# A change to a kernel

A Trainium2 kernel in raw Bass. Each change is traced through the code before it is run; then its result is given, and at the end why.

## The inputs

From the reference program:

~~~python
D_MODEL = 1024
BATCH = 1
SEQ = 1024
DEPTH = 1
DEC_BATCH = 8
DEC_SEQ = 8
PAST_LEN = 8192
PAGE_SIZE = 128
N_Q_HEADS = 8
N_KV_HEADS = 2
HEAD_DIM = 64
GQA_GROUP = N_Q_HEADS // N_KV_HEADS
ATT_WIDTH = N_Q_HEADS * HEAD_DIM
KV_WIDTH = N_KV_HEADS * HEAD_DIM
WINDOW = 128
ROPE_THETA = 500000.0
ROT_DIM = HEAD_DIM // 4
POOL_WINDOWS = (2, 4, 8, 16)
POOL_GROUPS = 4
POOL_WIDTH = D_MODEL - ATT_WIDTH
POOL_GROUP_DIM = POOL_WIDTH // POOL_GROUPS
POOL_STATE = 15
MIX_WIDTH = ATT_WIDTH + POOL_WIDTH
IN_WIDTH = ATT_WIDTH + 2 * KV_WIDTH + POOL_WIDTH
N_EXPERTS = 64
TOP_K = 8
N_EXPERT_GROUPS = 8
TOPK_GROUPS = 4
D_EXPERT = 256
D_SHARED = 256
ROUTED_SCALE = 2.5
EXPERT_BLOCK = 128
PLE_DIM = 256
EPS = 1e-6
kernel_name = 'hymba_swa_sink_pool_moe_ple_step'
_drawn_inputs = setup_inputs
def setup_inputs(seed: int = 0) -> dict:
    key = jax.random.key(seed)
    ks = jax.random.split(key, 32)
    def nrm(k, shape, scale):
        return jax.random.normal(k, shape, jnp.float32) * scale
    win = min(WINDOW, PAST_LEN)
    L = DEPTH
    return {
        'x_prompt': nrm(ks[0], (BATCH, SEQ, D_MODEL), 1.0),
        'x_sample': nrm(ks[1], (DEC_BATCH, DEC_SEQ, D_MODEL), 1.0),
        'cache_k': nrm(ks[2], (L, DEC_BATCH, win, N_KV_HEADS, HEAD_DIM), 1.0),
        'cache_v': nrm(ks[3], (L, DEC_BATCH, win, N_KV_HEADS, HEAD_DIM), 1.0),
        'state_pool': nrm(ks[4], (L, DEC_BATCH, POOL_STATE, POOL_WIDTH), 1.0),
        'p_prompt': nrm(ks[5], (L, BATCH, SEQ, PLE_DIM), 1.0),
        'p_sample': nrm(ks[6], (L, DEC_BATCH, DEC_SEQ, PLE_DIM), 1.0),
        'g_mix': 1.0 + nrm(ks[7], (L, D_MODEL), 0.02),
        'w_in': nrm(ks[8], (L, D_MODEL, IN_WIDTH), D_MODEL ** -0.5),
        'attn_sinks': nrm(ks[9], (L, N_Q_HEADS), 1.0),
        'w_pool': nrm(ks[10], (L, POOL_GROUPS, POOL_GROUP_DIM, POOL_GROUP_DIM), POOL_GROUP_DIM ** -0.5),
        'pool_scale': 1.0 + nrm(ks[11], (L, POOL_WIDTH), 0.1),
        'g_att_out': 1.0 + nrm(ks[12], (L, ATT_WIDTH), 0.02),
        'g_pool_out': 1.0 + nrm(ks[13], (L, POOL_WIDTH), 0.02),
        'w_out': nrm(ks[14], (L, MIX_WIDTH, D_MODEL), MIX_WIDTH ** -0.5),
        'g_ffn': 1.0 + nrm(ks[15], (L, D_MODEL), 0.02),
        'w_router': nrm(ks[16], (L, D_MODEL, N_EXPERTS), D_MODEL ** -0.5),
        'router_bias': nrm(ks[17], (L, N_EXPERTS), 0.01),
        'w_exp_gate': nrm(ks[18], (L, N_EXPERTS, D_MODEL, D_EXPERT), D_MODEL ** -0.5),
        'w_exp_up': nrm(ks[19], (L, N_EXPERTS, D_MODEL, D_EXPERT), D_MODEL ** -0.5),
        'w_exp_down': nrm(ks[20], (L, N_EXPERTS, D_EXPERT, D_MODEL), D_EXPERT ** -0.5),
        'w_sh_gate': nrm(ks[21], (L, D_MODEL, D_SHARED), D_MODEL ** -0.5),
        'w_sh_up': nrm(ks[22], (L, D_MODEL, D_SHARED), D_MODEL ** -0.5),
        'w_sh_down': nrm(ks[23], (L, D_SHARED, D_MODEL), D_SHARED ** -0.5),
        'g_ple': 1.0 + nrm(ks[24], (L, D_MODEL), 0.02),
        'w_ple_gate': nrm(ks[25], (L, D_MODEL, D_MODEL), D_MODEL ** -0.5),
        'w_ple_proj': nrm(ks[26], (L, PLE_DIM, D_MODEL), PLE_DIM ** -0.5),
        'g_final': 1.0 + nrm(ks[27], (D_MODEL,), 0.02),
    }
def setup_inputs(seed=0):
    import zlib
    import numpy as np
    out = dict(_drawn_inputs(seed))
    spreads = {}
    factors = {'g_ple': 154.406, 'g_final': 30.096}
    for name, (base, spread) in spreads.items():
        noise = np.random.default_rng([zlib.crc32(name.encode()), seed]).standard_normal(out[name].shape)
        drawn = base * np.exp(spread * noise) if base else spread * noise
        out[name] = jnp.asarray(drawn.astype(out[name].dtype))
    for name, factor in factors.items():
        out[name] = (out[name] * factor).astype(out[name].dtype)
    return out
~~~

## The kernel

This version passes the check below. Parts that the changes do not touch are left out, as marked.

~~~python
from contextlib import ExitStack
import numpy as np
import concourse.bass as bass
from concourse import mybir
F32 = mybir.dt.float32
F32R = mybir.dt.float32r
BF16 = mybir.dt.bfloat16
I32 = mybir.dt.int32
U32 = mybir.dt.uint32
ALU = mybir.AluOpType
ACT = mybir.ActivationFunctionType
AX = mybir.AxisListType
P = 128
D = 1024
SEQ = 1024
PROMPT_TILES = SEQ // P
SEQS = 8
STEPS = 8
NS = SEQS * STEPS
TILES = PROMPT_TILES + 1
SAMPLE = PROMPT_TILES
PAST = 8192
HEADS, KV_HEADS, HD = 8, 2, 64
GROUP = HEADS // KV_HEADS
ATT = HEADS * HD
KV = KV_HEADS * HD
POOL = D - ATT
IN_W = ATT + 2 * KV + POOL
K0, V0, U0 = ATT, ATT + KV, ATT + 2 * KV
WINDOW = 128
HALF = HD // 8
THETA = 500000.0
POOL_WINDOWS = (2, 4, 8, 16)
PG = len(POOL_WINDOWS)
PREFIX = 15
KC = D // P
E = 64
EG = 8
TOP = 8
TOP_GROUPS = 4
FE = 256
FC = FE // P
ROUTED_SCALE = 2.5
PLE = 256
EPS = 1e-6
SCALE = HD ** -0.5
NEG = -1e30
CAP = 212
ROUNDS = -(-(SEQ + NS) // CAP)
BLK = (P, CAP - P)
OVER_ROW = E * CAP
SPARE_ROW = OVER_ROW + (SEQ + NS) * TOP
Y_ROWS = SPARE_ROW + CAP
def after(eng, sem, value):
    if not (isinstance(value, int) and value <= 0):
        eng.wait_ge(sem, value)
def pool_after(pool, passed, sem, value):
    after(pool, sem, value)
    pool.sem_inc(passed, 1)
class Chain:
    def __init__(self, eng, sem):
        self.eng, self.sem, self.n = eng, sem, 0
    def did(self, ins):
        ins.then_inc(self.sem, 1)
        self.n += 1
    def wait(self):
        self.eng.wait_ge(self.sem, self.n)
    def clear(self):
        self.wait()
        self.eng.sem_clear(self.sem)
        self.n = 0
def rstd(own, pool, dst, src, width, half, ready):
    own.did(pool.tensor_scalar(dst, src, 1.0 / width, EPS, ALU.mult, ALU.add))
    own.wait()
    pool.tensor_tensor(dst, dst, half, ALU.pow).then_inc(ready, 1)
def build(nc, a, o, c):
    rows_dram = nc.dram_tensor("rows_dram", (TILES * P, D), F32, kind="Internal").ap()
    y_dram = nc.dram_tensor("y_dram", (Y_ROWS, D), F32, kind="Internal").ap()
    o_dram = nc.dram_tensor("o_dram", (4, P, HD), F32, kind="Internal").ap()
    with ExitStack() as ctx:
        def sb(name, shape, dt=F32):
            return ctx.enter_context(nc.sbuf_tensor(name, shape, dt))
        keep = dict(
            resid=sb("resid", [P, TILES, D]),
            ident=sb("ident", [P, P]),
            raw_g=sb("raw_g", [P, KC, FE]), raw_u=sb("raw_u", [P, KC, FE]), raw_d=sb("raw_d", [P, FC, D]),
            place=sb("place", [P, E + 2, TILES]),
            w8=sb("w8", [P, TILES, TOP]),
            slots=sb("slots", [P, TILES * TOP], I32),
            rounds=sb("rounds", [1, 1], I32),
            y_row=sb("y_row", [1, ROUNDS * E], I32),
            **{n: ctx.enter_context(nc.semaphore(n)) for n in ("g_ld", "u_ld", "d_ld", "passed")},
        )
        mixer(nc, a, o, c, keep, o_dram)
        router(nc, a, c, keep, rows_dram, y_dram)
        experts(nc, a, c, keep, rows_dram, y_dram)
        output(nc, a, o, keep, y_dram)
def mixer(nc, a, o, c, keep, o_dram):
    resid, ident = keep["resid"], keep["ident"]
    with ExitStack() as ctx:
        def sb(name, shape, dt=F32):
            return ctx.enter_context(nc.sbuf_tensor(name, shape, dt))
        def sem(name):
            return ctx.enter_context(nc.semaphore(name))
        w_in = sb("w_in", [P, KC, IN_W])
        w_out = sb("w_out", [P, KC, D])
        w_pool = sb("w_pool", [P, PG, P])
        g_mix = sb("g_mix", [P, D])
        g_mid = sb("g_mid", [P, D])
        p_scale = sb("p_scale", [P, POOL])
        sink = sb("sink", [P, HEADS])
        sink_s = sb("sink_s", [P, KV_HEADS])
        pick = sb("pick", [P, KV_HEADS, HEADS])
        picked = sb("picked", [P, KV_HEADS, HEADS])
        rope = sb("rope", [P, TILES, 2, HALF])
        amask = sb("amask", [P, 2, 2 * P])
        smask = sb("smask", [P, 2, P + NS])
        pmat = sb("pmat", [P, 3, PG, P])
        row = sb("row", [P, D])
        colT = sb("colT", [P, KC, P])
        z = sb("z", [P, IN_W])
        rt = sb("rt", [P, 4, HEADS + KV_HEADS, HALF])
        qT = sb("qT", [P, GROUP, P])
        kT = sb("kT", [P, 2 * P])
        v_prev = sb("v_prev", [P, KV])
        u_prev = sb("u_prev", [P, POOL])
        prob = sb("prob", [P, HEADS, 2 * P])
        probT = sb("probT", [P, HEADS, 2, P])
        dT = sb("dT", [P, PG, P])
        mix = sb("mix", [P, D])
        junk = sb("junk", [P, D], BF16)
        o_s = sb("o_s", [P, 4, HD])
        st = sb("st", [P, 8])
        half = sb("half", [P, 2])
        mx = sb("mx", [P, HEADS])
        m8 = sb("m8", [P, 3, HEADS])
        den = sb("den", [P, HEADS])
        rden = sb("rden", [P, HEADS])
        late = keep["raw_d"][:].rearrange("p f d -> p (f d)")
        vc = late[:, 0:SEQS * KV].rearrange("p (b k) -> p b k", b=SEQS)
        ustate = late[0:SEQS * PREFIX, 1024:1024 + POOL]
# ... lines 142 to 148 left out
        X = [ctx.enter_context(nc.psum_tensor(f"X{i}", [P, 512], F32)) for i in range(2)]
        Z = [ctx.enter_context(nc.psum_tensor(f"Z{i}", [P, 512], F32)) for i in range(2)]
        S = [ctx.enter_context(nc.psum_tensor(f"S{i}", [P, 512], F32)) for i in range(4)]
# ... lines 152 to 163 left out
        NCONST = 13
# ... lines 165 to 223 left out
        def _(pool):
            pool.memset(resid[NS:P, SAMPLE, :], 0.0).then_inc(zeroed, 1)
            pool.wait_ge(zeroed, 1)
            pool.memset(ident[:], 0.0).then_inc(ident_set, 1)
            pool.wait_ge(ident_set, 1)
            pool.affine_select(out=ident[:], in_=ident[:], compare_op=ALU.not_equal, fill=1.0, base=0,
                               pattern=[[-1, P]], channel_multiplier=1).then_inc(ident_set, 1)
            pool.memset(kT[:, 0:P], 0.0).then_inc(zeroed, 1)
            pool.memset(v_prev[:], 0.0).then_inc(zeroed, 1)
            pool.memset(u_prev[:], 0.0).then_inc(zeroed, 1)
            pool.memset(half[:], -0.5).then_inc(zeroed, 1)
            pool.wait_ge(zeroed, 5)
            own = Chain(pool, pool_own)
            def norms(t, n):
                pool_after(pool, keep["passed"], sumsq, t + 1)
                rstd(own, pool, st[0:n, 1:2], st[0:n, 0:1], D, half[0:n, 0:1], rstd_ready)
                pool_after(pool, keep["passed"], mix_sq, 2 * t + 2)
                rstd(own, pool, st[0:n, 4:6], st[0:n, 2:4], ATT, half[0:n, :], rstd_ready)
                own.clear()
            def keep_previous(t):
                pool_after(pool, keep["passed"], o_done, t + 1)
                pool.tensor_copy(kT[:, 0:P], kT[:, P:2 * P]).then_inc(prev_copied, 1)
                pool.tensor_copy(v_prev[:], z[:, V0:U0]).then_inc(prev_copied, 1)
                pool.tensor_copy(u_prev[:], z[:, U0:IN_W]).then_inc(prev_copied, 1)
            norms(0, P)
            keep_previous(0)
            with pool.Fori(1, PROMPT_TILES) as t:
                norms(t, P)
                keep_previous(t)
            norms(SAMPLE, NS)
        @block.tensor
        def _(pe):
            def transposes(t, n, ready, bank_free, done):
                pe.wait_ge(ready, t + 1)
                after(pe, bank_free, 2 * t)
                for b in range(2):
                    for k in range(4):
                        ins = pe.transpose(X[b][:, k * n:(k + 1) * n], row[0:n, (4 * b + k) * P:(4 * b + k + 1) * P],
                                           ident[0:n, 0:n])
                    ins.then_inc(done, 1)
# ... lines 264 to 384 left out
            def square_sum(t, n, src):
                act.activation(junk[0:n, :], src, ACT.Square, accum_out=st[0:n, 0:1]).then_inc(sumsq, 1)
            def col_copy(t, n, tr, ev):
                act.wait_ge(tr, 2 * t + 1)
                act.activation(colT[:, 0:4, 0:n], X[0][:, 0:4 * n].rearrange("p (k q) -> p k q", k=4),
                               ACT.Copy).then_inc(ev, 1)
# ... lines 391 to 400 left out
            def k_copy(t, n):
                act.wait_ge(qk_tr, t + 1)
                act.activation(kT[:, P:P + n], X[1][:, 0:n], ACT.Copy).then_inc(qk_ev, 1)
# ... lines 404 to 506 left out
            def pool_scale(t, n):
                dve.wait_ge(y_done, t + 1)
                dve.tensor_tensor(mix[0:n, ATT:D], X[0][0:n, :], p_scale[0:n, :], ALU.mult).then_inc(mix_raw, 1)
# ... lines 510 to 599 left out
def router(nc, a, c, keep, rows_dram, y_dram):
    resid, ident, place, w8, slots, rounds, y_row = (
        keep[n] for n in ("resid", "ident", "place", "w8", "slots", "rounds", "y_row"))
    LAST = TILES - 1
    with ExitStack() as ctx:
        def sb(name, shape, dt=F32):
            return ctx.enter_context(nc.sbuf_tensor(name, shape, dt))
        def sem(name):
            return ctx.enter_context(nc.semaphore(name))
# ... lines 609 to 641 left out
        prod = sb("prod", [P, TOP, E])
        maskf = sb("maskf", [P, E])
        maskb = sb("maskb", [P, E], BF16)
        sofar = sb("sofar", [P, E], BF16)
        pe_pos = sb("pe_pos", [P, E])
        sel8 = sb("sel8", [P, TOP])
        sums = sb("sums", [P, 2])
        tmp = sb("tmp", [P, 2, TILES * TOP])
        top = sb("top", [1, 2])
        cnt = sb("cnt", [1, 6, E])
        one_f = sb("one_f", [1, P])
        shift = sb("shift", [P, E])
        X = [ctx.enter_context(nc.psum_tensor(f"RX{i}", [P, 512], F32)) for i in range(2)]
        R, G, U, C = (ctx.enter_context(nc.psum_tensor(n, [P, 512], F32)) for n in ("RR", "RG", "RU", "RC"))
        Y = [ctx.enter_context(nc.psum_tensor(f"RY{i}", [P, 512], F32)) for i in range(2)]
        w_ld, sumsq, row_ready, row_st, x_tr, x_ev, r_done, g_done, u_done, e_ready, s_ready, h_ready, y_done = (
            sem(n) for n in ("w_ld2", "sumsq2", "row_ready", "row_st", "x_tr2", "x_ev2", "r_done", "g_done", "u_done",
                             "e_ready", "s_ready", "h_ready2", "y_done2"))
        y_added, mask_ready, placed, consts, count_done = (
            sem(n) for n in ("y_added", "mask_ready", "placed", "consts2", "count_done"))
        shift_ready, rounds_known, cleared = sem("shift_ready"), sem("rounds_known"), sem("cleared")
        dve_own, pool_own, rstd_ready = sem("dve_own_router"), sem("pool_own_router"), sem("rstd_ready2")
        block = ctx.enter_context(nc.Block())
        @block.sync
        def _(sp):
            for dst, src in ((g_ffn[:], a["g_ffn"][0:1, :].broadcast_to([P, D])),
                             (w_r[:], a["w_router"][0].rearrange("(p k) e -> p k e", k=KC)),
                             (s_gate[:], a["w_sh_gate"][0].rearrange("(p k) f -> p k f", k=KC)),
                             (s_up[:], a["w_sh_up"][0].rearrange("(p k) f -> p k f", k=KC)),
                             (s_down[:], a["w_sh_down"][0].rearrange("(f p) d -> p f d", p=P)),
                             (bias[:], a["router_bias"][0:1, :].broadcast_to([P, E])),
                             (tri_f[:], c["tri"]), (iota_e[:], c["iota_e"]), (valid[:], c["valid"])):
                sp.dma_start(dst, src).then_inc(w_ld, 16)
            sp.dma_start(keep["raw_d"][:], a["w_exp_down"][0, 0].rearrange("(f p) d -> p f d", p=P)).then_inc(
                keep["d_ld"], 16)
            with sp.Fori(0, TILES) as t:
                at = sp.snap(t * P)
                sp.wait_ge(row_ready, t + 1)
                sp.dma_start(rows_dram[bass.ds(at, P)], row[:]).then_inc(row_st, 16)
            sp.wait_ge(row_st, 16 * TILES)
            sp.wait_ge(rounds_known, 1)
            n_rounds = sp.value_load(rounds[0:1, 0:1], min_val=1, max_val=ROUNDS)
            with sp.If(n_rounds > 1):
                whole = (Y_ROWS - OVER_ROW) // P
                with sp.Fori(0, whole) as i:
                    at = sp.snap(i * P + OVER_ROW)
                    sp.dma_start(y_dram[bass.ds(at, P)], zero[:]).then_inc(cleared, 16)
                rest = Y_ROWS - OVER_ROW - whole * P
                sp.dma_start(y_dram[Y_ROWS - rest:Y_ROWS], zero[0:rest, :]).then_inc(cleared, 16)
                sp.wait_ge(cleared, 16 * whole + 16)
        @block.gpsimd
        def _(pool):
            pool.memset(ones[:], 1.0).then_inc(consts, 1)
            pool.memset(sofar[:], 0.0).then_inc(consts, 1)
            pool.memset(place[:, E:E + 2, :], 0.0).then_inc(consts, 1)
            pool.memset(half[:], -0.5).then_inc(consts, 1)
            pool.memset(zero[:], 0.0).then_inc(consts, 1)
            pool.wait_ge(consts, 5)
            own = Chain(pool, pool_own)
            with pool.Fori(0, TILES) as t:
                pool_after(pool, keep["passed"], sumsq, t + 1)
                rstd(own, pool, st[:, 2:3], st[:, 0:1], D, half[:], rstd_ready)
                own.clear()
        @block.tensor
        def _(pe):
            def tile(t):
                pe.wait_ge(row_ready, t + 1)
                after(pe, x_ev, 2 * t)
                for b in range(2):
                    for k in range(4):
                        ins = pe.transpose(X[b][:, k * P:(k + 1) * P], row[:, (4 * b + k) * P:(4 * b + k + 1) * P],
                                           ident[:])
                    ins.then_inc(x_tr, 1)
                pe.wait_ge(x_ev, 2 * t + 2)
                after(pe, s_ready, t)
                for k in range(KC):
                    ins = pe.matmul(R[:, 0:E], colT[:, k, :], w_r[:, k, :], start=(k == 0), stop=(k == KC - 1))
                ins.then_inc(r_done, 1)
                after(pe, h_ready, t)
                for bank, w, done in ((G, s_gate, g_done), (U, s_up, u_done)):
                    for f in range(FC):
                        for k in range(KC):
                            ins = pe.matmul(bank[:, f * P:(f + 1) * P], w[:, k, f * P:(f + 1) * P], colT[:, k, :],
                                            start=(k == 0), stop=(k == KC - 1))
                    ins.then_inc(done, 1)
                pe.wait_ge(mask_ready, t + 1)
                after(pe, placed, t)
                pe.matmul(C[:, 0:E], tri[:], maskb[:], start=True, stop=False)
                pe.matmul(C[:, 0:E], ones[:], sofar[:], start=False, stop=True).then_inc(count_done, 1)
                pe.wait_ge(h_ready, t + 1)
                after(pe, y_added, 2 * t)
                for half in range(2):
                    for f in range(FC):
                        ins = pe.matmul(Y[half][:], hid[:, f, :], s_down[:, f, half * 512:(half + 1) * 512],
                                        start=(f == 0), stop=(f == FC - 1))
                    ins.then_inc(y_done, 1)
            pe.wait_ge(w_ld, 16 * 9)
            pe.wait_ge(consts, 5)
            tile(0)
            with pe.Fori(1, TILES) as t:
                tile(t)
            pe.wait_ge(placed, TILES)
            pe.matmul(C[0:1, 0:E], ones[:, 0:1], sofar[:], start=True, stop=True).then_inc(count_done, 1)
            pe.wait_ge(shift_ready, 1)
            pe.matmul(C[:, 0:E], one_f[:], cnt[:, 5, :], start=True, stop=True).then_inc(count_done, 1)
        @block.scalar
        def _(act):
            def square_sum(t):
                act.activation(junk[:], resid[:, t, :], ACT.Square, accum_out=st[:, 0:1]).then_inc(sumsq, 1)
            def tile(t, then):
                act.wait_ge(x_tr, 2 * t + 1)
                act.activation(colT[:, 0:4, :], X[0][:].rearrange("p (k q) -> p k q", k=4),
                               ACT.Copy).then_inc(x_ev, 1)
                act.wait_ge(row_ready, t + 1)
                then()
                act.wait_ge(r_done, t + 1)
                act.activation(score[:], R[:, 0:E], ACT.Exp, scale=-1.0).then_inc(e_ready, 1)
                act.wait_ge(g_done, t + 1)
                act.activation(sg[:, 0, :], G[:, 0:FC * P], ACT.Exp, scale=-1.0).then_inc(e_ready, 1)
            square_sum(0)
            tile(0, lambda: square_sum(1))
            with act.Fori(1, LAST) as t:
                tile(t, lambda: square_sum(t + 1))
            tile(LAST, lambda: None)
        @block.vector
        def _(dve):
# ... lines 768 to 836 left out
            def places(t):
# ... lines 838 to 840 left out
                own.wait()
                own.did(dve.tensor_copy(place[:, 0:E, t], pe_pos[:]))
                own.did(dve.tensor_tensor(sofar[:], sofar[:], maskf[:], ALU.add))
                hot_sum(pe_pos[:], pos8[:, t, :])
                own.wait()
                dve.tensor_copy(sums[:, 0:1], sums[:, 1:2]).then_inc(placed, 1)
            def shared(t):
# ... lines 848 to 855 left out
                dve.tensor_tensor(hid[:].rearrange("p f q -> p (f q)"), sg[:, 1, :], U[:, 0:FC * P],
                                  ALU.mult).then_inc(h_ready, 1)
            def tile(t, then):
                dve.wait_ge(x_tr, 2 * t + 2)
# ... lines 860 to 870 left out
            dve.wait_ge(w_ld, 16 * 9)
            dve.wait_ge(consts, 5)
            own.did(dve.tensor_copy(tri[:], tri_f[:]))
            own.wait()
# ... lines 875 to 925 left out
            own.clear()
            dve.wait_ge(rounds_known, 1)
            n_rounds = dve.value_load(rounds[0:1, 0:1], min_val=1, max_val=ROUNDS)
            with dve.If(n_rounds > 1):
                for t in range(TILES):
                    own.did(dve.tensor_tensor(
                        hot[:], iota_e[:].rearrange("p (a e) -> p a e", a=1).broadcast_to([P, TOP, E]),
                        idx8[:, t, :].rearrange("p (k e) -> p k e", e=1).broadcast_to([P, TOP, E]), ALU.is_equal))
                    own.wait()
                    hot_sum(shift[:], sel8[:])
                    own.did(dve.tensor_scalar(v8[:], pos8[:, t, :], CAP + 0.5, None, ALU.is_gt))
                    own.wait()
                    own.did(dve.tensor_tensor(sel8[:], sel8[:], v8[:], ALU.mult))
                    own.wait()
                    own.did(dve.tensor_tensor(row_of[:, t * TOP:(t + 1) * TOP], row_of[:, t * TOP:(t + 1) * TOP],
                                              sel8[:], ALU.add))
                own.clear()
            own.did(dve.tensor_tensor(
                tmp[:, 1, :].rearrange("p (t k) -> p t k", k=TOP), row_of.rearrange("p (t k) -> p t k", k=TOP),
                valid[:].rearrange("p (t k) -> p t k", k=1).broadcast_to([P, TILES, TOP]), ALU.mult))
            own.wait()
            own.did(dve.tensor_copy(slots[:], tmp[:, 1, :]))
            own.wait()
def experts(nc, a, c, keep, rows_dram, y_dram):
    ident, place, rounds, y_row = (keep[n] for n in ("ident", "place", "rounds", "y_row"))
    raw = dict(g=keep["raw_g"], u=keep["raw_u"], d=keep["raw_d"])
    ld = dict(g=keep["g_ld"], u=keep["u_ld"], d=keep["d_ld"])
    with ExitStack() as ctx:
        def sb(name, shape, dt=F32):
            return ctx.enter_context(nc.sbuf_tensor(name, shape, dt))
        def sem(name):
            return ctx.enter_context(nc.semaphore(name))
        hi = {m: sb(f"hi_{m}", list(raw[m].shape), F32R) for m in "gud"}
        lo = {m: sb(f"lo_{m}", list(raw[m].shape), F32R) for m in "gud"}
        x_hi = sb("x_hi", [P, KC, CAP], F32R)
        x_lo = sb("x_lo", [P, KC, CAP], F32R)
        h_hi = sb("h_hi", [P, FC, CAP], F32R)
        h_lo = sb("h_lo", [P, FC, CAP], F32R)
        rows = sb("rows", [P, 2, D])
        y = sb("y", [P, 2, D])
        sig = sb("sig", [P, FC, CAP])
        h1 = sb("h1", [P, FC, CAP])
        h2 = sb("h2", [P, FC, CAP])
        hot = sb("hot_slots", [P, TILES, 2 * P], BF16)
        iota1_f = sb("iota1_f", [P, CAP])
        iota1 = sb("iota1", [P, CAP], BF16)
        tok_f = sb("tok_f", [P, TILES, 2])
        tok = sb("tok", [P, TILES, 2], BF16)
        idx = sb("idx", [P, 2], I32)
        idx_f = sb("idx_f", [P, 2])
        warm = sb("warm", [1, 2])
        GU = [ctx.enter_context(nc.psum_tensor(f"GU{i}", [P, 512], F32)) for i in range(2)]
        T = [ctx.enter_context(nc.psum_tensor(f"T{i}", [P, 512], F32)) for i in range(4)]
        Y = [ctx.enter_context(nc.psum_tensor(f"Y{i}", [P, 512], F32)) for i in range(2)]
        L = GU[0][:, 2 * CAP:2 * CAP + 4]
        hi_set = {m: sem(f"hi_set_{m}") for m in "gud"}
        lo_set = {m: sem(f"lo_set_{m}") for m in "gud"}
        consts, hot_ready, l_done, idx_ready, rows_ld, x_tr, x_hi_ev, x_lo_ev = (
            sem(n) for n in ("consts3", "hot_ready", "l_done", "idx_ready", "rows_ld", "x_tr3", "x_hi_ev", "x_lo_ev"))
        g_used, gu_done, sig_ready, h_ready, y_done, y_ev, y_st = (
            sem(n) for n in ("g_used", "gu_done", "sig_ready", "h_ready3", "y_done3", "y_ev", "y_st"))
        act_passed, warmed = sem("act_passed"), sem("warmed")
        dve_own, pool_on = sem("dve_own_experts"), sem("pool_on")
        NJ = E + 1
        NL = E + 2
        block = ctx.enter_context(nc.Block())
        def each_round(eng, body):
            n = eng.value_load(rounds[0:1, 0:1], min_val=1, max_val=ROUNDS)
            with eng.Fori(0, n) as r:
                body(r)
        @block.sync
        def _(sp):
            def load(e, m):
                for name, w in (("g", "w_exp_gate"), ("u", "w_exp_up"), ("d", "w_exp_down")):
                    src = a[w][0][bass.ds(e, 1)]
                    src = (src.rearrange("e (f p) d -> p (e f) d", p=P) if name == "d" else
                           src.rearrange("e (p k) f -> p (e k) f", k=KC))
                    sp.wait_ge(lo_set[name], m + 1)
                    sp.dma_start(raw[name][:], src).then_inc(ld[name], 16)
            sp.dma_start(iota1_f[:], c["iota1"]).then_inc(y_st, 16)
            sp.dma_start(tok_f[:], c["tok"]).then_inc(consts, 16)
            def one_round(r):
                with sp.Fori(0, E - 1) as n:
                    e = sp.snap(n + 1)
                    load(e, r * E + n)
                load(0, r * E + (E - 1))
            each_round(sp, one_round)
        @block.gpsimd
        def _(pool):
            pool.memset(hot[:, :, CAP:2 * P], 0.0).then_inc(pool_on, 1)
            pool.memset(warm[:], 0.0).then_inc(pool_on, 1)
            def one_round(r):
                with pool.Fori(0, NL) as k:
                    pool_after(pool, keep["passed"], idx_ready, r * NL + k + 2)
                    pool_after(pool, keep["passed"], x_tr, 4 * (r * NJ + k) + 1)
                    for b in range(2):
                        pool.indirect_dma_start(
                            out=rows[0:BLK[b], b, :], out_offset=None, in_=rows_dram[:, :],
                            in_offset=bass.IndirectOffsetOnAxis(ap=idx[0:BLK[b], b:b + 1], axis=0),
                        ).then_inc(rows_ld, 16)
                pool_after(pool, keep["passed"], rows_ld, 32 * NL * r + 32 * NL)
            each_round(pool, one_round)
        @block.tensor
        def _(pe):
            def three(out, lhs, rhs, first, last):
                for i, (x, w) in enumerate(((0, 0), (0, 1), (1, 0))):
                    ins = pe.matmul(out, lhs[x], rhs[w], start=first and i == 0, stop=last and i == 2)
                return ins
            def make_list(j, used=None):
                pe.wait_ge(hot_ready, j + 1)
                pe.wait_ge(idx_ready, j + 1)
                if used is not None:
                    pe.wait_ge(h_ready, used)
                for b in range(2):
                    for t in range(TILES):
                        ins = pe.matmul(L[:, 2 * b:2 * b + 2], hot[:, t, b * P:(b + 1) * P], tok[:, t, :],
                                        start=(t == 0), stop=(t == TILES - 1))
                ins.then_inc(l_done, 1)
            def transposes(j, gathered):
                pe.wait_ge(rows_ld, 32 * gathered)
                for i in range(4):
                    bank = T[i]
                    if i == 0:
                        pe.wait_ge(x_lo_ev, 4 * j + 1)
                    for k in range(2):
                        for b in range(2):
                            ins = pe.transpose(bank[:, k * CAP + b * P:k * CAP + b * P + BLK[b]],
                                               rows[0:BLK[b], b, (2 * i + k) * P:(2 * i + k + 1) * P],
                                               ident[0:BLK[b], 0:BLK[b]])
                    ins.then_inc(x_tr, 1)
            def gate_up(m):
                for mat, off in (("g", 0), ("u", CAP)):
                    pe.wait_ge(lo_set[mat], m + 1)
                    for f in range(FC):
                        for k in range(KC):
                            w = slice(f * P, (f + 1) * P)
                            ins = three(GU[f][:, off:off + CAP], (hi[mat][:, k, w], lo[mat][:, k, w]),
                                        (x_hi[:, k, :], x_lo[:, k, :]), k == 0, k == KC - 1)
                        if mat == "u":
                            ins.then_inc(gu_done, 1)
                    if mat == "g":
                        ins.then_inc(g_used, 1)
            def down(m):
                pe.wait_ge(lo_set["d"], m + 1)
                for q in range(4):
                    b, half = divmod(q, 2)
                    rows_b = slice(b * P, b * P + BLK[b])
                    cols = slice(half * 512, (half + 1) * 512)
                    pe.wait_ge(y_ev, 4 * m + q + 1)
                    for f in range(FC):
                        if q == 0:
                            pe.wait_ge(h_ready, 2 * m + f + 1)
                        ins = three(Y[half][0:BLK[b], :], (h_hi[:, f, rows_b], h_lo[:, f, rows_b]),
                                    (hi["d"][:, f, cols], lo["d"][:, f, cols]), f == 0, f == FC - 1)
                    ins.then_inc(y_done, 1)
            pe.wait_ge(consts, 16)
            pe.wait_ge(pool_on, 1)
            def one_round(r):
                make_list(r * NL)
                transposes(r * NJ, r * NL + 1)
                make_list(r * NL + 1)
                with pe.Fori(0, E) as n:
                    pe.wait_ge(x_lo_ev, 4 * (r * NJ + n) + 5)
                    pe.wait_ge(idx_ready, r * NL + n + 3)
                    gate_up(r * E + n)
                    transposes(r * NJ + n + 1, r * NL + n + 2)
                    make_list(r * NL + n + 2, 2 * (r * E + n) + 2)
                    down(r * E + n)
            each_round(pe, one_round)
        @block.scalar
        def _(act):
            def split_hi(name, m, parts=1, part=0):
                n = raw[name].shape[1] // parts
                w = slice(part * n, (part + 1) * n)
                ins = act.activation(hi[name][:, w, :], raw[name][:, w, :], ACT.Copy)
                if part == parts - 1:
                    ins.then_inc(hi_set[name], 1)
            def x_parts(j):
                for i in range(4):
                    act.wait_ge(x_tr, 4 * j + i + 2)
                    act.activation(x_hi[:, 2 * i:2 * i + 2, :], T[i][:, 0:2 * CAP].rearrange(
                        "p (k q) -> p k q", k=2), ACT.Copy).then_inc(x_hi_ev, 1)
            act.sem_inc(x_tr, 1)
            act.sem_inc(y_ev, 1)
            act.wait_ge(pool_on, 2)
            for name in "gud":
                act.wait_ge(ld[name], 16)
                split_hi(name, 0)
            def copy_out(m, q):
                b, half = divmod(q, 2)
                act.wait_ge(y_done, 4 * m + q + 1)
                act.activation(y[0:BLK[b], b, half * 512:(half + 1) * 512], Y[half][0:BLK[b], :],
                               ACT.Copy).then_inc(y_ev, 1)
            def store(first, m, b):
                at = act.snap(first + b * P)
                act.wait_ge(y_ev, 4 * m + 2 * b + 4)
                act.dma_start(y_dram[bass.ds(at, BLK[b])], y[0:BLK[b], b, :]).then_inc(y_st, 16)
            def one_round(r):
                x_parts(r * NJ)
                with act.Fori(0, E) as n:
                    m = r * E + n
                    j = r * NJ + n + 1
                    first = act.value_load(y_row[0:1, bass.ds(m, 1)], min_val=0, max_val=SPARE_ROW)
                    act.activation(warm[:], warm[:], ACT.Sigmoid).then_inc(warmed, 1)
                    act.wait_ge(ld["g"], 16 * m + 32)
                    act.wait_ge(g_used, m + 1)
                    split_hi("g", m + 1)
                    for f in range(FC):
                        act.wait_ge(gu_done, 2 * m + f + 1)
                        act.activation(sig[:, f, :], GU[f][:, 0:CAP], ACT.Sigmoid).then_inc(sig_ready, 1)
                    x_parts(j)
                    act.wait_ge(ld["u"], 16 * m + 32)
                    split_hi("u", m + 1)
                    act.wait_ge(y_st, 32 * m + 16)
                    copy_out(m, 0)
                    copy_out(m, 1)
                    store(first, m, 0)
                    copy_out(m, 2)
                    copy_out(m, 3)
                    store(first, m, 1)
                    act.wait_ge(ld["d"], 16 * m + 32)
                    split_hi("d", m + 1)
                act.wait_ge(y_st, 32 * E * r + 32 * E + 16)
                act.sem_inc(act_passed, 1)
            each_round(act, one_round)
        @block.vector
        def _(dve):
            own = Chain(dve, dve_own)
            def split_lo(name, m):
                dve.wait_ge(hi_set[name], m + 1)
                dve.tensor_tensor(lo[name][:], raw[name][:], hi[name][:].bitcast(F32),
                                  ALU.subtract).then_inc(lo_set[name], 1)
            def one_hot(j, e):
                dve.wait_ge(l_done, j + 1)
                dve.tensor_tensor(hot[:, :, 0:CAP],
                                  iota1[:].rearrange("p (a s) -> p a s", a=1).broadcast_to([P, TILES, CAP]),
                                  place[:, e, :].rearrange("p (t a) -> p t a", a=1).broadcast_to([P, TILES, CAP])
                                  if isinstance(e, int) else
                                  place[:, bass.ds(e, 1), :].rearrange("p a t -> p t a").broadcast_to(
                                      [P, TILES, CAP]),
                                  ALU.is_equal).then_inc(hot_ready, 1)
            def to_index(j):
                dve.wait_ge(l_done, j + 2)
                own.did(dve.tensor_reduce(idx_f[:], L.rearrange("p (b a) -> p b a", a=2), AX.X, ALU.add))
                own.wait()
                dve.tensor_copy(idx[:], idx_f[:]).then_inc(idx_ready, 1)
            def x_parts(j):
                for i in range(4):
                    w = slice(2 * i, 2 * i + 2)
                    dve.wait_ge(x_hi_ev, 4 * j + i + 1)
                    dve.tensor_tensor(x_lo[:, w, :], T[i][:, 0:2 * CAP].rearrange("p (k q) -> p k q", k=2),
                                      x_hi[:, w, :].bitcast(F32), ALU.subtract).then_inc(x_lo_ev, 1)
            def hidden(m, f):
                dve.wait_ge(sig_ready, 2 * m + f + 1)
                own.did(dve.tensor_tensor(h1[:, f, :], sig[:, f, :], GU[f][:, 0:CAP], ALU.mult))
                own.wait()
                own.did(dve.tensor_tensor(h2[:, f, :], h1[:, f, :], GU[f][:, CAP:2 * CAP], ALU.mult))
                own.wait()
                own.did(dve.tensor_copy(h_hi[:, f, :], h2[:, f, :]))
                own.wait()
                dve.tensor_tensor(h_lo[:, f, :], h2[:, f, :], h_hi[:, f, :].bitcast(F32),
                                  ALU.subtract).then_inc(h_ready, 1)
            dve.sem_inc(l_done, 1)
            dve.sem_inc(idx_ready, 1)
            dve.sem_inc(x_lo_ev, 1)
            dve.sem_inc(y_ev, 1)
            dve.wait_ge(consts, 16)
            dve.wait_ge(y_st, 16)
            own.did(dve.tensor_copy(iota1[:], iota1_f[:]))
            own.did(dve.tensor_copy(tok[:], tok_f[:]))
            own.clear()
            for name in "gud":
                split_lo(name, 0)
            def one_round(r):
                one_hot(r * NL, 0)
                to_index(r * NL)
                one_hot(r * NL + 1, 1)
                x_parts(r * NJ)
                to_index(r * NL + 1)
                own.clear()
                with dve.Fori(0, E) as n:
                    m = r * E + n
                    one_hot(r * NL + n + 2, dve.snap(n + 2))
                    split_lo("g", m + 1)
                    hidden(m, 0)
                    hidden(m, 1)
                    x_parts(r * NJ + n + 1)
                    split_lo("u", m + 1)
                    to_index(r * NL + n + 2)
                    split_lo("d", m + 1)
                    own.clear()
                dve.wait_ge(rows_ld, 32 * NL * r + 32 * NL)
                own.did(dve.tensor_scalar(place[:], place[:], -float(CAP), None, ALU.add))
                own.clear()
            each_round(dve, one_round)
def output(nc, a, o, keep, y_dram):
    resid, ident, w8, slots = (keep[n] for n in ("resid", "ident", "w8", "slots"))
    LAST = TILES - 1
    with ExitStack() as ctx:
        def sb(name, shape, dt=F32):
            return ctx.enter_context(nc.sbuf_tensor(name, shape, dt))
        def sem(name):
            return ctx.enter_context(nc.semaphore(name))
        w_gate = sb("w_gate", [P, KC, D])
        w_proj = sb("w_proj", [P, PLE // P, D])
        ple = sb("ple", [P, TILES, PLE])
        g_ple = sb("g_ple", [P, D])
        g_fin = sb("g_fin", [P, D])
        yk = sb("yk", [P, TOP, D])
        idx = sb("idx_k", [P, TOP], I32)
        wk = sb("wk", [P, TOP])
        ple_t = sb("ple_t", [P, PLE])
        row = sb("row4", [P, D])
        colT = sb("colT4", [P, KC, P])
        pT = sb("pT", [P, PLE // P, P])
        gate = sb("gate", [P, D])
        inj = sb("inj", [P, D])
        out = sb("out", [P, D])
        junk = sb("junk4", [P, D], BF16)
        st = sb("st4", [P, 8])
        half = sb("half4", [P, 1])
        X = [ctx.enter_context(nc.psum_tensor(f"OX{i}", [P, 512], F32)) for i in range(2)]
        XP = ctx.enter_context(nc.psum_tensor("OXP", [P, 512], F32))
        J = [ctx.enter_context(nc.psum_tensor(f"OJ{i}", [P, 512], F32)) for i in range(2)]
        G = [ctx.enter_context(nc.psum_tensor(f"OG{i}", [P, 512], F32)) for i in range(2)]
        w_ld, zeroed, idx_ready, wk_ready, added, sumsq, row_ready, x_tr, x_ev = (
            sem(n) for n in ("w_ld4", "zeroed4", "idx_ready4", "wk_ready", "added4", "sumsq4", "row_ready4", "x_tr4",
                             "x_ev4"))
        p_ready, p_tr, p_ev, j_done, g_done, g_ready, injected, fin_sq, out_ready, out_st = (
            sem(n) for n in ("p_ready4", "p_tr", "p_ev", "j_done", "g_done4", "g_ready", "injected", "fin_sq",
                             "out_ready", "out_st"))
        y_ld = [sem(f"y_ld{k}") for k in range(TOP)]
        dve_own = sem("dve_own_output")
        pool_own, rstd_ready, fin_ready = sem("pool_own_output"), sem("rstd_ready4"), sem("fin_ready")
        block = ctx.enter_context(nc.Block())
        @block.sync
        def _(sp):
            sp.dma_start(g_ple[:], a["g_ple"][0:1, :].broadcast_to([P, D])).then_inc(w_ld, 16)
            sp.dma_start(ple[:, 0:PROMPT_TILES, :], a["p_prompt"][0, 0].rearrange("(t p) d -> p t d", p=P)).then_inc(
                w_ld, 16)
            sp.dma_start(ple[0:NS, SAMPLE, :], a["p_sample"][0].rearrange("b s d -> (b s) d")).then_inc(w_ld, 16)
            sp.dma_start(w_proj[:], a["w_ple_proj"][0].rearrange("(f p) d -> p f d", p=P)).then_inc(w_ld, 16)
            sp.dma_start(w_gate[:], a["w_ple_gate"][0].rearrange("(p k) n -> p k n", k=KC)).then_inc(w_ld, 16)
            sp.dma_start(g_fin[:], a["g_final"].rearrange("(a d) -> a d", a=1).broadcast_to([P, D])).then_inc(w_ld, 16)
            with sp.Fori(0, PROMPT_TILES) as t:
                at = sp.snap(t * P)
                sp.wait_ge(out_ready, t + 1)
                sp.dma_start(o["y_prompt"][0][bass.ds(at, P)], out[:]).then_inc(out_st, 16)
            sp.wait_ge(out_ready, TILES)
            sp.dma_start(o["y_sample"].rearrange("b s d -> (b s) d"), out[0:NS, :]).then_inc(out_st, 16)
            sp.wait_ge(out_st, 16 * TILES)
        @block.gpsimd
        def _(pool):
            pool.memset(ple[NS:P, SAMPLE, :], 0.0).then_inc(zeroed, 1)
            pool.wait_ge(zeroed, 1)
            n_rounds = pool.value_load(keep["rounds"][0:1, 0:1], min_val=1, max_val=ROUNDS)
            def tile(t):
                pool_after(pool, keep["passed"], added, TOP * t)
                pool.tensor_copy(idx[:], slots[:, bass.ds(t * TOP, TOP)]).then_inc(idx_ready, 1)
                pool.tensor_copy(wk[:], w8[:, t, :]).then_inc(wk_ready, 1)
                pool_after(pool, keep["passed"], idx_ready, t + 1)
                for several, table in ((n_rounds < 2, y_dram[0:OVER_ROW, :]), (n_rounds > 1, y_dram[:, :])):
                    with pool.If(several):
                        for k in range(TOP):
                            pool.indirect_dma_start(
                                out=yk[:, k, :], out_offset=None, in_=table,
                                in_offset=bass.IndirectOffsetOnAxis(ap=idx[:, k:k + 1], axis=0)).then_inc(y_ld[k], 16)
                pool_after(pool, keep["passed"], p_tr, t)
                pool.tensor_copy(ple_t[:], ple[:, t, :]).then_inc(p_ready, 1)
            pool.memset(half[:], -0.5).then_inc(zeroed, 1)
            pool.wait_ge(zeroed, 2)
            pool.wait_ge(w_ld, 16 * 6)
            own = Chain(pool, pool_own)
            def norm_in(t):
                pool_after(pool, keep["passed"], sumsq, t + 1)
                rstd(own, pool, st[:, 1:2], st[:, 0:1], D, half[:], rstd_ready)
            def norm_out(t):
                pool_after(pool, keep["passed"], fin_sq, t + 1)
                rstd(own, pool, st[:, 5:6], st[:, 4:5], D, half[:], fin_ready)
                own.clear()
            tile(0)
            norm_in(0)
            own.clear()
            with pool.Fori(0, LAST) as t:
                tile(t + 1)
                norm_in(t + 1)
                norm_out(t)
            norm_out(LAST)
        @block.tensor
        def _(pe):
            def tile(t):
                pe.wait_ge(p_ready, t + 1)
                after(pe, p_ev, t)
                for f in range(PLE // P):
                    ins = pe.transpose(XP[:, f * P:(f + 1) * P], ple_t[:, f * P:(f + 1) * P], ident[:])
                ins.then_inc(p_tr, 1)
                pe.wait_ge(row_ready, t + 1)
                after(pe, x_ev, 2 * t)
                for b in range(2):
                    for k in range(4):
                        ins = pe.transpose(X[b][:, k * P:(k + 1) * P], row[:, (4 * b + k) * P:(4 * b + k + 1) * P],
                                           ident[:])
                    ins.then_inc(x_tr, 1)
                pe.wait_ge(p_ev, t + 1)
                after(pe, injected, 2 * t)
                for half in range(2):
                    for f in range(PLE // P):
                        ins = pe.matmul(J[half][:], pT[:, f, :], w_proj[:, f, half * 512:(half + 1) * 512],
                                        start=(f == 0), stop=(f == PLE // P - 1))
                    ins.then_inc(j_done, 1)
                pe.wait_ge(x_ev, 2 * t + 2)
                after(pe, g_ready, 2 * t)
                for half in range(2):
                    for k in range(KC):
                        ins = pe.matmul(G[half][:], colT[:, k, :], w_gate[:, k, half * 512:(half + 1) * 512],
                                        start=(k == 0), stop=(k == KC - 1))
                    ins.then_inc(g_done, 1)
            pe.wait_ge(w_ld, 16 * 6)
            tile(0)
            with pe.Fori(1, TILES) as t:
                tile(t)
        @block.scalar
        def _(act):
            def square_sum(t):
                act.wait_ge(added, TOP * t + TOP)
                act.activation(junk[:], resid[:, t, :], ACT.Square, accum_out=st[:, 0:1]).then_inc(sumsq, 1)
            def tile(t, then):
                act.wait_ge(p_tr, t + 1)
                act.activation(pT[:].rearrange("p f q -> p (f q)"), XP[:, 0:PLE], ACT.Copy).then_inc(p_ev, 1)
                act.wait_ge(x_tr, 2 * t + 1)
                act.activation(colT[:, 0:4, :], X[0][:].rearrange("p (k q) -> p k q", k=4),
                               ACT.Copy).then_inc(x_ev, 1)
                then()
                for half in range(2):
                    act.wait_ge(g_done, 2 * t + half + 1)
                    act.activation(gate[:, half * 512:(half + 1) * 512], G[half][:], ACT.Sigmoid).then_inc(g_ready, 1)
                act.wait_ge(injected, 2 * t + 2)
                act.activation(junk[:], resid[:, t, :], ACT.Square, accum_out=st[:, 4:5]).then_inc(fin_sq, 1)
            square_sum(0)
            tile(0, lambda: square_sum(1))
            with act.Fori(1, LAST) as t:
                tile(t, lambda: square_sum(t + 1))
            tile(LAST, lambda: None)
        @block.vector
        def _(dve):
            own = Chain(dve, dve_own)
            def gather_sum(t):
                dve.wait_ge(wk_ready, t + 1)
                for k in range(TOP):
                    dve.wait_ge(y_ld[k], 16 * (t + 1))
                    if k:
                        dve.wait_ge(added, TOP * t + k)
                    dve.scalar_tensor_tensor(out=resid[:, t, :], in0=yk[:, k, :], scalar=wk[:, k:k + 1],
                                             in1=resid[:, t, :], op0=ALU.mult, op1=ALU.add).then_inc(added, 1)
            def norm(t):
                dve.wait_ge(rstd_ready, t + 1)
                dve.scalar_tensor_tensor(out=row[:].rearrange("p (k q) -> p q k", k=KC),
                                         in0=resid[:, t, :].rearrange("p (q k) -> p q k", k=KC), scalar=st[:, 1:2],
                                         in1=g_ple[:].rearrange("p (q k) -> p q k", k=KC),
                                         op0=ALU.mult, op1=ALU.mult).then_inc(row_ready, 1)
            def tile(t, then):
                dve.wait_ge(x_tr, 2 * t + 2)
                dve.tensor_copy(colT[:, 4:8, :], X[1][:].rearrange("p (k q) -> p k q", k=4)).then_inc(x_ev, 1)
                then()
                for half in range(2):
                    w = slice(half * 512, (half + 1) * 512)
                    dve.wait_ge(g_ready, 2 * t + half + 1)
                    dve.wait_ge(j_done, 2 * t + half + 1)
                    own.did(dve.tensor_tensor(inj[:, w], gate[:, w], J[half][:], ALU.mult))
                    own.wait()
                    dve.tensor_tensor(resid[:, t, w], resid[:, t, w], inj[:, w], ALU.add).then_inc(injected, 1)
                dve.wait_ge(fin_ready, t + 1)
                after(dve, out_st, 16 * t)
                dve.scalar_tensor_tensor(out=out[:], in0=resid[:, t, :], scalar=st[:, 5:6], in1=g_fin[:],
                                         op0=ALU.mult, op1=ALU.mult).then_inc(out_ready, 1)
                own.clear()
            dve.wait_ge(w_ld, 16 * 6)
            dve.wait_ge(zeroed, 1)
            gather_sum(0)
            norm(0)
            def following(t):
                gather_sum(t + 1)
                norm(t + 1)
            tile(0, lambda: following(0))
            with dve.Fori(1, LAST) as t:
                tile(t, lambda: following(t))
            tile(LAST, lambda: None)
def constants():
# ... lines 1414 to 1464 left out
OUTS = {
# ... lines 1466 to 1471 left out
def kernel(**inputs):
# ... lines 1473 to 1476 left out
    def declare(prefix, named):
        aps = {}
        for name, x in named.items():
            x = np.ascontiguousarray(x)
            arrays[f"{prefix}_{name}"] = x
            aps[name] = nc.dram_tensor(f"{prefix}_{name}", x.shape, mybir.dt.from_np(x.dtype),
# ... lines 1483 to 1486 left out
    o = {name: nc.dram_tensor(f"out_{name}", shape, F32, kind="ExternalOutput").ap() for name, shape in OUTS.items()}
# ... lines 1488 to 1491 left out
~~~

## The check

Each version is built for the chip and then run in the instruction-level simulator with its race detector on. The run must end, and the outputs must be finite and agree with the reference within bounds. A version can fail by a data race, a semaphore race, a deadlock, NaN or inf, wrong values, a read of memory that it has not written, or a refusal by the build. The simulator fills memory that was never written with NaN and refuses most reads of bytes that still belong to an earlier tile. The race detector takes semaphore waits and drains, with what follows from them, as order. Queue order serves between TensorE's matmuls and transposes, except in the row-tile case below; on another engine it does not order a compute instruction's write after an earlier compute instruction's read, whatever the distance. It also counts as data races, when nothing orders them, two engines on one PSUM bank and 32-partition quadrant, reads included; two matmuls from different row tiles of one tiling mode into one bank and quadrant; and two Pool instructions in which different Q7 cores both read or both write the same 16 partitions, the cores being counted from each operand's start partition. A wait on an engine's compute instruction covers its earlier compute instructions. Most reads of SBUF or PSUM bytes last written under another tensor's name are refused, padding included.

## Change 1, to the kernel above

~~~diff
--- before.py
+++ after.py
@@ -84,7 +84,7 @@
             resid=sb("resid", [P, TILES, D]),
             ident=sb("ident", [P, P]),
             raw_g=sb("raw_g", [P, KC, FE]), raw_u=sb("raw_u", [P, KC, FE]), raw_d=sb("raw_d", [P, FC, D]),
-            place=sb("place", [P, E + 2, TILES]),
+            place=sb("place", [P, E + 3, TILES]),
             w8=sb("w8", [P, TILES, TOP]),
             slots=sb("slots", [P, TILES * TOP], I32),
             rounds=sb("rounds", [1, 1], I32),
@@ -693,7 +693,7 @@
         def _(pool):
             pool.memset(ones[:], 1.0).then_inc(consts, 1)
             pool.memset(sofar[:], 0.0).then_inc(consts, 1)
-            pool.memset(place[:, E:E + 2, :], 0.0).then_inc(consts, 1)
+            pool.memset(place[:, E:E + 3, :], 0.0).then_inc(consts, 1)
             pool.memset(half[:], -0.5).then_inc(consts, 1)
             pool.memset(zero[:], 0.0).then_inc(consts, 1)
             pool.wait_ge(consts, 5)
@@ -977,7 +977,7 @@
         GU = [ctx.enter_context(nc.psum_tensor(f"GU{i}", [P, 512], F32)) for i in range(2)]
         T = [ctx.enter_context(nc.psum_tensor(f"T{i}", [P, 512], F32)) for i in range(4)]
         Y = [ctx.enter_context(nc.psum_tensor(f"Y{i}", [P, 512], F32)) for i in range(2)]
-        L = GU[0][:, 2 * CAP:2 * CAP + 4]
+        L = T[3][:, 2 * CAP:2 * CAP + 4]
         hi_set = {m: sem(f"hi_set_{m}") for m in "gud"}
         lo_set = {m: sem(f"lo_set_{m}") for m in "gud"}
         consts, hot_ready, l_done, idx_ready, rows_ld, x_tr, x_hi_ev, x_lo_ev = (
@@ -988,6 +988,7 @@
         dve_own, pool_on = sem("dve_own_experts"), sem("pool_on")
         NJ = E + 1
         NL = E + 2
+        NH = E + 3
         block = ctx.enter_context(nc.Block())
         def each_round(eng, body):
             n = eng.value_load(rounds[0:1, 0:1], min_val=1, max_val=ROUNDS)
@@ -1031,11 +1032,10 @@
                 for i, (x, w) in enumerate(((0, 0), (0, 1), (1, 0))):
                     ins = pe.matmul(out, lhs[x], rhs[w], start=first and i == 0, stop=last and i == 2)
                 return ins
-            def make_list(j, used=None):
-                pe.wait_ge(hot_ready, j + 1)
+            def make_list(j, h, rows_read):
+                pe.wait_ge(hot_ready, h + 1)
                 pe.wait_ge(idx_ready, j + 1)
-                if used is not None:
-                    pe.wait_ge(h_ready, used)
+                pe.wait_ge(x_lo_ev, rows_read)
                 for b in range(2):
                     for t in range(TILES):
                         ins = pe.matmul(L[:, 2 * b:2 * b + 2], hot[:, t, b * P:(b + 1) * P], tok[:, t, :],
@@ -1081,15 +1081,14 @@
             pe.wait_ge(consts, 16)
             pe.wait_ge(pool_on, 1)
             def one_round(r):
-                make_list(r * NL)
+                make_list(r * NL, r * NH, 4 * r * NJ + 1)
                 transposes(r * NJ, r * NL + 1)
-                make_list(r * NL + 1)
+                make_list(r * NL + 1, r * NH + 1, 4 * r * NJ + 5)
                 with pe.Fori(0, E) as n:
                     pe.wait_ge(x_lo_ev, 4 * (r * NJ + n) + 5)
-                    pe.wait_ge(idx_ready, r * NL + n + 3)
                     gate_up(r * E + n)
+                    make_list(r * NL + n + 2, r * NH + n + 2, 4 * (r * NJ + n) + 5)
                     transposes(r * NJ + n + 1, r * NL + n + 2)
-                    make_list(r * NL + n + 2, 2 * (r * E + n) + 2)
                     down(r * E + n)
             each_round(pe, one_round)
         @block.scalar
@@ -1202,16 +1201,18 @@
                 one_hot(r * NL + 1, 1)
                 x_parts(r * NJ)
                 to_index(r * NL + 1)
+                one_hot(r * NL + 2, 2)
                 own.clear()
                 with dve.Fori(0, E) as n:
                     m = r * E + n
-                    one_hot(r * NL + n + 2, dve.snap(n + 2))
+                    following = dve.snap(n + 3)
                     split_lo("g", m + 1)
                     hidden(m, 0)
                     hidden(m, 1)
                     x_parts(r * NJ + n + 1)
                     split_lo("u", m + 1)
                     to_index(r * NL + n + 2)
+                    one_hot(r * NL + n + 3, following)
                     split_lo("d", m + 1)
                     own.clear()
                 dve.wait_ge(rows_ld, 32 * NL * r + 32 * NL)
~~~

### Trace

1. The diff by hunk.
- `place` becomes `[P, E + 3, TILES]`, 36 bytes more per partition.
- The router's Pool memset covers `E:E + 3`, still one increment of `consts`.
- `L` moves from bank `GU[0]` to bank `T[3]`, columns 424:428.
- `NH = E + 3 = 67` is new; `NL = 66`, `NJ = 65`.
- `make_list` waits `hot_ready >= h + 1`, `idx_ready >= j + 1`, `x_lo_ev >= rows_read`; the `h_ready` wait goes.
- PE loop: the `idx_ready >= r*NL + n + 3` wait goes; `make_list` moves before `transposes`.
- DVE: `one_hot(r*NL + 2, 2)` joins the prologue; the loop's `one_hot` moves after `to_index` and reads column `n + 3`.

2. `place`: is every column read also written? The last trip, n = 63, reads column 66, inside 67 columns. Columns 0:64 come from `tensor_copy(place[:, 0:E, t], pe_pos[:])`, columns 64:67 from the memset, which `dve.wait_ge(consts, 5)` still counts. Router lines 875 to 925 are left out; the verdict does not rest on them.

3. `hot_ready` counts. Per round the DVE issues 3 + 64 = 67 `one_hot` calls, matching NH. List i of round r waits `r*67 + i + 1`, the call with column i. The PE consumes 66 lists; the 67th `hot` is never read. `one_hot(j)` waits `l_done >= j + 1`. With the initial `sem_inc(l_done, 1)`, list j brings `l_done` to j + 2, so this is list j − 1 finished, the last reader of `hot`. At n = 63, j = r*66 + 66 waits r*66 + 67, which list r*66 + 65 delivers. The overwrite of `hot` is ordered after its PE readers.

4. Round boundary on `hot`. The extra call and the next round's `one_hot(r*NL, 0)` both write `hot`. Between them lie `split_lo("d")`, then the `tensor_scalar` on `place` with `own.clear()`, a wait on a later DVE instruction that covers the extra call. The `tensor_scalar` overwrites `place` after the extra call reads it: `own.clear()` at the trip's end waits only up to the reduce in `to_index`, which precedes that `one_hot`, and `rows_ld` traces back to the `idx` copy, also earlier. This write after a read looks unordered. It is a second candidate race, met only at the end of round 0.

5. Bank `T[3]`: who touches it now? PE writes `L` (quadrants 0 to 3) and, in `transposes` with i = 3, columns 0:424. ACT reads columns 0:424 in `x_parts`. DVE reads columns 0:424 in `x_parts` and `L` in `to_index`. The Trainium skill, "PSUM — Partial Sum Buffer", states that two engines on one bank and quadrant collide even on disjoint columns and even as two readers. Each pair needs a semaphore chain.

6. Accumulation bits. `make_list` runs b = 0 fully, then b = 1, each opening with `start=(t == 0)`. The transposes do not accumulate, and none falls inside a list's group, since all are on the PE in program order. `start` clears bits, not data, so `L` and the transposed columns keep their values.

7. Prologue, r = 0. List 0 waits `x_lo_ev >= 1`, the initial increment. `to_index(0)` waits `l_done >= 2`, reduces `L`, waits on itself, and its copy brings `idx_ready` to 2. Pool k = 0 waits `idx_ready >= 2` and gathers; `transposes(0, 1)` waits `rows_ld >= 32`. So the `T[3]` transposes follow the DVE read of `L`. List 1 waits `x_lo_ev >= 5`, the DVE's read of `T[3]`, which itself waited `x_hi_ev >= 4`, ACT's read. `to_index(1)` waits `l_done >= 3`. Every pair in the prologue has a chain.

8. Trip n = 0 on the PE: `gate_up(0)`, then list 2 waits `hot_ready >= 3` (the new prologue call), `idx_ready >= 3` (`to_index(1)` done) and `x_lo_ev >= 5`. Its write of `L` follows all earlier readers of `T[3]`, and `l_done` becomes 4. `transposes(1, 2)` waits `rows_ld >= 64`, the gather k = 1, which needed `idx_ready >= 3` and `x_tr >= 5`. `x_tr` goes 6 to 9, `T[3]` last.

9. Trip n = 0 on the DVE: is `to_index(2)` apart from those transposes? It waits only `l_done >= 4`, but it stands after `x_parts(1)`, whose i = 3 step waits `x_hi_ev >= 8`. ACT gives that after `x_tr >= 4 + 3 + 2 = 9`, the `T[3]` transposes. So the reduce of `L` follows both the PE's writes and ACT's read of that bank. `L` still holds list 2, as the transposes stop at column 424.

10. The next writers of `T[3]`, trip n = 1: list 3 waits `idx_ready >= 4`, the copy of `to_index(2)`, and `x_lo_ev >= 9`. `transposes(2, 3)` comes after it in PE order and waits `rows_ld >= 96`. For n = 30: list 32 waits `idx_ready >= 33`, `hot_ready >= 33`, `x_lo_ev >= 125`, all produced in DVE trip 29. For n = 63: list 65 waits 66, 66, 257, from trip 62. In round 1, list 66 waits `idx_ready >= 67`, `hot_ready >= 68`, `x_lo_ev >= 261`, matching 1 + 66, 67 + 1 and 1 + 4·65. No PSUM conflict appears on `T[3]`.

11. Removed waits. The `idx_ready` and `h_ready` waits protected `L` inside `GU[0]`. Did they also order `gate_up(n + 1)` after `hidden(n)`? `x_lo_ev >= 4(n + 1) + 5` comes from `x_parts`, which follows `hidden` on the DVE, and `down(n)` waits `h_ready`. ACT's sigmoid reads precede `hidden` through `sig_ready`. The `GU` banks stay ordered.

12. `idx` overwrite: the copy in `to_index(j)` against gather j − 1, which reads `idx`. For j = n + 2 it follows `x_parts(n + 1)`, hence the transposes that waited `rows_ld >= 32(n + 2)`, gather n + 1 complete. For j = 1 `x_parts(0)` does likewise. `rows_ld`: gather k + 1 is issued only after `x_tr >= 4(k + 1) + 1`, after the PE passed the wait for 32(k + 1), so counts do not mix.

13. Deadlock? List n + 2 needs only DVE trip n − 1 up to its `one_hot`, which needs list n + 1. DVE trip n needs `hi_set`, `sig_ready` and `x_hi_ev`, from `gate_up(n)` and `transposes(n + 1)`; gather n + 1 needs `idx_ready >= n + 3`, from trip n − 1. `split_lo("d")` needs ACT's copies after `down(n)`, which waits `lo_set["d"] >= n + 1` from the earlier trip. No cycle forms.

14. Back to step 4, at n = 63. DVE order: reduce (last `own.did`), `idx` copy, `one_hot(66)` reading `place[:, 66, :]`, `split_lo("d", 64)`, `own.clear()`, `wait_ge(rows_ld, 32·66)`, then `tensor_scalar(place[:], place[:], ...)` writing all 67 columns. No wait names `hot_ready >= 67`: the PE's highest in round 0 is 66. `hi_set["d"] >= 65` follows `down(63)`, which follows PE's wait on `hot_ready >= 66` only. `lo_set["d"]` from the later `split_lo` is waited on by SP and PE, never by the DVE before this write. In the earlier code the last `one_hot` opened the trip, so the `own.wait()` calls in `hidden` covered it. Now nothing does, unless the loop exit drains the engine; the Trainium skill does not say that it does. The check takes no queue order for a write after a read on the DVE, and the write runs even when `rounds` is 1.

15. Weighing. The PSUM move, the counts and the deadlock question close in steps 5 to 13. The write of `place` after the last `one_hot`'s read has no ordering wait on any schedule and is reached at the end of round 0. The forecast is a data race on `place` within the DVE.

Verdict before the run: it fails with a data race (chance of passing: 14 in 100).

### Result

The version failed with a data race.

~~~text
RaceCondition: Single-core race (core 0)
WRITE(place) without proper synchronization with prior op READ(place) which is DVE instruction #1918, but this WRITE is only synchronized with DVE instructions through #1917.
Prior Instruction I-2633 : DVE TensorTensor out=[dt.bfloat16@hot_slots_set:[[2304, 128], [256, 9], [1, 212]]] in=[dt.bfloat16@iota1_set:[[212, 128], [0, 9], [1, 212]], dt.float32@place_set:R[DVE_tmp_2640][[603, 128], [1, 9], [0, 212]]] op=AluOpType.is_equal  update:S[hot_ready]++1
Current Instruction I-2653 : DVE TensorScalarPtr wait:S[rows_ld]>=R[DVE_tmp_2650] out=[dt.float32@place_set:[[603, 128], [1, 603]]] in=[dt.float32@place_set:[[603, 128], [1, 603]], -212] op0=AluOpType.add reverse0=False op1=AluOpType.bypass reverse1=False apply_transpose=False is_tensor_scalar_addr=False is_scalar_tensor_tensor=False is_tensor_tensor_scan=False negate_second_output=False  update:S[dve_own_experts]++1
~~~

## Trying a fix

Step 14 found this fault: I-2633 is the trip's `one_hot` reading `place`, I-2653 the round-end `tensor_scalar`, ordered only through #1917, one short of #1918. Waiting for all `NH` counts of `hot_ready` covers that read and keeps the early call.

~~~diff
--- before.py
+++ after.py
@@ -1217,4 +1217,5 @@
                     own.clear()
                 dve.wait_ge(rows_ld, 32 * NL * r + 32 * NL)
+                dve.wait_ge(hot_ready, r * NH + NH)
                 own.did(dve.tensor_scalar(place[:], place[:], -float(CAP), None, ALU.add))
                 own.clear()
~~~

Each round issues 3 + 64 = 67 `one_hot` calls, so `hot_ready` reaches `r * NH + NH` without any further PE action, and the wait cannot block on list work. The next increment stands after it on the DVE. It also orders the next round's first write of `hot`. The remaining risk is a fault hidden behind this one, in the shared bank `T[3]` or in the next round's counts; steps 7 to 10 make that unlikely. Chance of passing: 88 in 100.

The patched version passed the check.

The run confirms that the awaited count orders the round-end write of `place` and that the wait does not block; the patched version was not run on a chip. The patch cures the reported race: the order comes from the read's own increment. By the code no output depended on that order. The early `one_hot` and `L` in `T[3]` stay. What is given up is only the freedom of the `tensor_scalar` to start before the round's last `one_hot` has completed.

## Why change 1 failed

The rule comes from the check's description: on the DVE, queue order does not order a write after an earlier read, whatever the distance; a wait that covers the read does. In the starting kernel the last `one_hot` opened its trip, and the `own.wait()` calls in `hidden` covered it.

On a chip the racing read fills a `hot` that no matmul reads before it is rewritten, so by the code a disturbed read reaches no output and only the checker objects (not run).

The trace in hindsight. The forecast was right. Step 14 decided it, on the suspicion raised in step 4. Step 2 noted left-out router lines without resting on them. The result settles the doubt of step 14: the loop exit gave no order that the detector counts. The trace named no second fault; "second candidate race" in step 4 is this same pair, and its "only at the end of round 0" holds only as "first met there": by the code the pair recurs at the end of every round. The patched version keeps `L` in `T[3]` and the change's waits, and its pass agrees with steps 5 to 13 in the simulator; no printed message shows whether the run reached round 1, so the round 1 counts of step 10 rest on the code.

To carry over. When an instruction moves to the tail of a loop body, past the engine's last counted self-wait, take the last trip and check which wait covers it before the next write, in a later trip or after the loop, to a buffer that it reads. A call whose increment no wait covers before that write, here the 67th `one_hot`, is a place to look.
